# A change to a kernel

A Trainium2 kernel in raw Bass. Each change is traced through the code before it is run; then its result is given, and at the end why.

## The inputs

From the reference program:

~~~python
D_MODEL = 1024
BATCH = 1
SEQ = 512
DEPTH = 2
CHUNK = 64
N_META = 16
N_A_LAYERS = DEPTH // 2
N_B_LAYERS = DEPTH - N_A_LAYERS
D_RNN = 3 * D_MODEL // 2
N_LRU_BLOCKS = 16
LRU_BLOCK = D_RNN // N_LRU_BLOCKS
LRU_C = 8.0
CONV_A_WIDTH = 4
N_FOX_HEADS = 16
FOX_HEAD_DIM = D_MODEL // N_FOX_HEADS
Q_BLOCK = 128
D_FF = ((8 * D_MODEL // 3 + 255) // 256) * 256
CONV_F_WIDTH = 3
DN_ALPHA = (2 * DEPTH) ** 0.25
DN_BETA = (8 * DEPTH) ** -0.25
LN_EPS = 1e-5
SSD_D_INNER = D_MODEL
SSD_HEADDIM = 64
SSD_HEADS = SSD_D_INNER // SSD_HEADDIM
SSD_GROUPS = 2
SSD_STATE = 128
SSD_CONV = 5
SSD_CHUNK = 128
MLSTM_D = D_MODEL
MLSTM_HEADS = 8
MLSTM_HEADDIM = MLSTM_D // MLSTM_HEADS
MLSTM_CHUNK = 128
GLA_HEADS = 4
GLA_DK = D_MODEL // 2
GLA_DV = D_MODEL
GLA_HEAD_DK = GLA_DK // GLA_HEADS
GLA_HEAD_DV = GLA_DV // GLA_HEADS
GLA_RANK = 16
GLA_TAU = 16.0
GLA_CHUNK = 64
FFN_DIM = 11 * D_MODEL // 4
FFN_CONV = 3
NORM_EPS = 1e-6
SSD_XBC = SSD_D_INNER + 2 * SSD_GROUPS * SSD_STATE
def setup_inputs(seed=0):
    out = dict(first_inputs(seed))
    for name, value in second_inputs(seed + 1).items():
        if name != "x":
            out[name + "_2"] = value
    return out
def setup_inputs(seed=0):
    import zlib
    import numpy as np
    out = dict(_drawn_inputs(seed))
    spreads = {}
    factors = {'a_b_r': 25.186, 'a_b_i': 8.0, 'ab_ig_bias_2': 8.0}
    for name, (base, spread) in spreads.items():
        noise = np.random.default_rng([zlib.crc32(name.encode()), seed]).standard_normal(out[name].shape)
        drawn = base * np.exp(spread * noise) if base else spread * noise
        out[name] = jnp.asarray(drawn.astype(out[name].dtype))
    for name, factor in factors.items():
        out[name] = (out[name] * factor).astype(out[name].dtype)
    return out
~~~

## The kernel

This version passes the check below. Parts that the changes do not touch are left out, as marked.

~~~python
from contextlib import ExitStack
import concourse.bass as bass
from concourse import mybir
import numpy as np
F32 = mybir.dt.float32
ALU = mybir.AluOpType
ACT = mybir.ActivationFunctionType
AXX = mybir.AxisListType.X
ds = bass.ds
P = 128
D = 1024
KD = D // P
# ... lines 13 to 15 left out
T2 = SEQ
HALF = T1 // 2
# ... lines 18 to 20 left out
NF = DFF // P
SLOTS = 4
BUFS = 4
# ... lines 24 to 26 left out
UNITS = {}
# ... lines 28 to 31 left out
    UNITS[_name] = _u
    _u += _count
N_UNITS = _u
# ... lines 35 to 47 left out
BODIES, CHUNKS = {}, {}
CHUNK_LAST = []
# ... lines 50 to 52 left out
    BODIES[_name], CHUNKS[_name] = _b, len(CHUNK_LAST)
# ... lines 54 to 59 left out
class Chain:
    def __init__(self, eng, sem):
        self.eng, self.sem, self.n, self.at = eng, sem, 0, 0
# ... lines 63 to 69 left out
        self.at = i * per
    def end(self, trips):
        assert self.n - self.start == self.per, ("per", self.n - self.start)
        self.n += (trips - 1 + self.begin) * self.per
        self.at = 0
def build(nc, x_t, units, cols, gate_w2, out):
    ctx = ExitStack()
    with ctx:
# ... lines 78 to 81 left out
        X = sb("residual", [P, KD, T1])
        Z = sb("stream", [P, KD, T1])
        A = sb("acts", [P, NF, T1])
        W = sb("w_ring", [P, SLOTS, KD, P])
        PAR = sb("params", [P, N_COLS])
        ID = sb("identity", [P, P])
# ... lines 88 to 92 left out
        LOWER = sb("keep_l_ge_s", [P, P])
        UPPER = sb("keep_l_le_s", [P, P])
        NORM_MU = sb("norm_mu", [P, T1])
        NORM_R = sb("norm_r", [P, T1])
        SMALL = sb("small", [P, 192])
        SCR = sb("scratch", [P, 20200])
        PS = ctx.enter_context(nc.psum_tensor("psum", [P, 8, 512], F32))
        PSF = PS[:, :, :].rearrange("p b c -> p (b c)")
        SQ_AT = 0
        def scratch(at, *shape):
            n = int(np.prod(shape))
            v = SCR[:, at:at + n]
            if len(shape) == 2:
                v = v.rearrange("p (a b) -> p a b", a=shape[0])
            if len(shape) == 3:
                v = v.rearrange("p (a b c) -> p a b c", a=shape[0], b=shape[1])
            return v
        def ps_tile(bank, T, rows=P):
# ... lines 111 to 115 left out
        def col(name, k=0, rows=P):
            if isinstance(k, int):
                return PAR[0:rows, COLS[name] + k:COLS[name] + k + 1]
            return PAR[0:rows, ds(k + COLS[name], 1)]
        w_full = [sem(f"w_full{b}") for b in range(SLOTS)]
        w_started = sem("w_started")
        tile_full = sem("tile_full")
        tile_free = sem("tile_free")
# ... lines 124 to 135 left out
        def S(name):
            if name not in sems:
                sems[name] = sem(name)
            return sems[name]
# ... lines 140 to 167 left out
        def weight(q, n):
            return q_sb[:, 4 * q + n - 1, :, :]
        def kept(q, n, H):
            return q_st[:, 4 * q + n - 1, 0:H]
        def quad_bank(q, p, H):
            return PS[:, 3 * q + BANK_OF[p], 0:H]
        def product_done(i, b, p, q, before=0):
            return i * 14 + (14 * (b + 1 - before) + POS[p, q] + 1)
        def weight_ready(i, b, n, q):
            return i * 8 + (8 * b + 4 * q + n)
        def copy_done(i, b, n, q, before=0):
            return i * 8 + (8 * (b + 1 - before) + 2 * (n - 1) + q + 1)
        def add_done(i, b, what, q, before=0):
            return i * 6 + (6 * (b + 1 - before) + 2 * ("11", "22", "12").index(what) + q + 1)
        def moving_ready(chunk, n):
            return 4 * chunk + n
        def out_of(name):
            return {"lru": "lru_out", "fox": "fox_out", "mix": "mix_out", "gla": "gla_out"}.get(name, name)
        def z_ready(name, k):
            last = CHUNK_LAST[CHUNKS[out_of(name)] + {"lru": 1, "fox": 0, "mix": 1, "gla": 0}.get(name, 3)]
            return add_done(0, last - 1 + k // 4, "12", (k // 2) % 2)
        def slot_left(u):
            plain = 0
            for name, first in UNITS.items():
                end = min([x for x in UNITS.values() if x > first], default=N_UNITS)
                if name in BODIES and first <= u < end:
                    body, j = divmod(u - first, 4)
                    b, q = BODIES[name] + body, j // 2
                    if j % 2:
                        return [(q_product, product_done(0, b, 4, q)), (q_weight, weight_ready(0, b, 3, q))]
                    return [(q_product, product_done(0, b, 2, q)), (q_weight, weight_ready(0, b, 4, q))]
                if name == "fox_f" and first <= u < end:
                    return [(fx_product, fx_done(0, 6))]
# ... lines 201 to 212 stand in the diff
        block = ctx.enter_context(nc.Block())
# ... lines 214 to 220 stand in the diff
        TILES["end"] = n
        CH = [(P * q, P) for q in range(SEQ // P)] + [(SEQ, META)]
        STEPS = [(ch, hh) for ch in range(len(CH)) for hh in range(2)]
        NS = len(STEPS)
        FX_STEPS = KD * NS
        fx_q, fx_k = [scratch(1056 * q, 2, T1) for q in range(2)], [scratch(2112 + 1056 * q, 2, T1) for q in range(2)]
# ... lines 227 to 232 left out
        FX_GATES = (64, 0)
        FX_ORDER = (1, 2, 6, 7, 4, 5, 3)
        fx_product, fx_weight, fx_moving = S("fx_product"), S("fx_weight"), S("fx_moving")
        fx_kept, fx_added, fx_turned, fx_values, fx_gate = S("fx_kept"), S("fx_added"), S("fx_turned"), S("fx_values"), S("fx_gate")
        FX_PIECES = (((0, 1), (0, 2)), ((0, 6),), ((0, 7),), ((0, 4), (0, 5)), ((0, 3), (1, 1)), ((1, 2), (1, 6)), ((1, 7),),
                     ((1, 4), (1, 5)), ((1, 3),), ("turn",))
        def fx_done(Q, p):
            return 7 * Q + FX_ORDER.index(p) + 1
        def fx_summed(Q, what):
            return 3 * Q + ("11", "22", "12").index(what) + 1
# ... lines 243 to 256 left out
        def fox_pe(pe, unit, buffer_free, gemm, gemm_tokens, h):
            def product(i, q, p):
                Q = 2 * i + q
                slot = lambda row: unit(UNITS["fox"] + 4 * i, 0, 0, 2 * q + row)
                if p == 1:
                    if Q > 0:
                        pe.wait_ge(fx_kept, fx_state(Q - 1, 4))
# ... lines 264 to 266 left out
                    weights, moving = lambda k: W[:, s, k, :], lambda k: h(k)[:, 0:HALF]
                if p == 2:
                    if Q > 0:
                        pe.wait_ge(fx_added, fx_summed(Q - 1, "12"))
                    s = slot(0)
                    weights, moving = lambda k: W[:, s, 4 + k, :], lambda k: h(4 + k)[:, 0:HALF]
                if p == 6:
                    pe.wait_ge(fx_weight, 4 * Q + 2)
                    pe.wait_ge(fx_moving, 2)
                    pe.wait_ge(fx_kept, fx_state(Q, 1))
                    weights, moving = lambda k: weight(q, 2)[:, k, :], lambda k: fx_tb[:, 1, k, :]
                if p == 7:
                    pe.wait_ge(fx_weight, 4 * Q + 3)
                    pe.wait_ge(fx_moving, 3)
                    pe.wait_ge(fx_kept, fx_state(Q, 2))
                    weights, moving = lambda k: weight(q, 3)[:, k, :], lambda k: fx_tb[:, 2, k, :]
                if p == 4:
                    pe.wait_ge(fx_moving, 4)
                    pe.wait_ge(fx_kept, fx_state(Q, 3))
                    s = slot(1)
                    weights, moving = lambda k: W[:, s, 4 + k, :], lambda k: fx_tb[:, 3, k, :]
                if p == 5:
                    pe.wait_ge(fx_weight, 4 * Q + 1)
                    pe.wait_ge(fx_added, fx_summed(Q, "11"))
                    weights, moving = lambda k: weight(q, 1)[:, k, :], lambda k: fx_tb[:, 0, k, :]
                if p == 3:
                    pe.wait_ge(fx_weight, 4 * Q + 4)
                    pe.wait_ge(fx_added, fx_summed(Q, "22"))
                    weights, moving = lambda k: weight(q, 4)[:, k, :], lambda k: h(4 + k)[:, HALF:T1]
                for k in range(4):
                    if Q == 0 and p in (1, 2):
                        pe.wait_ge(*when("ffn0", "x", (k if p == 1 else 4 + k) + 1))
                    mm = nc.tensor.matmul(fx_bank(p), weights(k), moving(k), start=(p in (1, 2, 5) and k == 0), stop=(k == 3),
                                          skip_group_check=True)
                mm.then_inc(fx_product, 1)
            def turn_values(i):
                pe.wait_ge(fx_kept, fx_state(2 * i + 1, 4))
                pe.wait_ge(fx_added, fx_summed(2 * i + 1, "12"))
# ... lines 305 to 313 left out
            def scores(m):
                i, n, ch, hh, qs, qn, ke = fox_place(m)
                base = fox_scores_at(m)
                if n == 0:
                    pe.wait_ge(fx_kept, fx_state(2 * i, 4))
                    pe.wait_ge(fx_added, fx_summed(2 * i, "12"))
                    pe.wait_ge(S("fx_sel"), 2 * i + 2)
                freed = i * NS if n < 2 else m - 1 if n < 8 else m
                if freed > 0:
                    pe.wait_ge(S("fx_exp"), freed)
                apart(pe)
                for a, b in [(0, min(ke, 512))] + ([(512, ke)] if ke > 512 else []):
                    da = max(a, qs)
                    mm = nc.tensor.matmul(PSF[0:qn, base + a:base + b], fx_q[i % 2][:, hh, qs:ke], fx_k[i % 2][:, hh, a:b], start=True, stop=(da >= b))
                    if da < b:
                        mm = nc.tensor.matmul(PSF[0:qn, base + da:base + b], MASK_ID[0:qn, 0:qn], MASK_ADD[0:qn, da - qs:b - qs],
                                              start=False, stop=True)
                mm.then_inc(S("fx_s"), 1)
            def turn(m):
                i, n, ch, hh, qs, qn, ke = fox_place(m)
                pe.wait_ge(S("fx_share"), m + 1)
                if m >= 2:
                    pe.wait_ge(S("fx_pt"), m - 1)
                apart(pe)
                for kb in range(ch + 1):
                    ks, kn = CH[kb]
                    at = P * kb if kb < 4 else 16
                    mm = nc.tensor.transpose(PS[0:kn, m % 2, at:at + qn], fx_p[0:qn, m % 2, ks:ks + kn], ID[0:qn, 0:qn])
                mm.then_inc(S("fx_tr"), 1)
            def weigh(m):
                i, n, ch, hh, qs, qn, ke = fox_place(m)
                half = slice(64 * hh, 64 * hh + 64)
# ... lines 346 to 374 left out
        def fox_act(act, c, full):
            def keep(i, q, p):
                Q, scale = 2 * i + q, 1.0 if q else 0.125
                n = (1, 6, 7, 4).index(p) + 1
                act.wait_ge(fx_product, fx_done(Q, p))
                if p == 4 and q == 0:
                    for hh in range(2):
                        half = slice(64 * hh, 64 * hh + 64)
# ... lines 383 to 549 left out
        NC4 = T2 // P
# ... lines 551 to 563 left out
        sd_sel = SMALL[:, 120:136]
        SD_PICK = A[:, :, :].rearrange("p n t -> p (n t)")[0:48, 16 * T1:16 * T1 + 2048].rearrange("p (h c) -> p h c", h=16)
        row_g, row_m = (A[0:48, q, 0:T2] for q in (20, 21))
        MIXC = sb("mixer_columns", [P, 2, 4, 48])
        g_cols, fl_cols = (MIXC[:, q, :, :] for q in range(2))
# ... lines 569 to 572 left out
        ML_NEG_M = sb("mlstm_rows", [48, T2])
# ... lines 574 to 588 left out
            pe.wait_ge(tile_free, BUFS + TILES["ssd_pre"])
# ... lines 590 to 595 left out
                    mm = nc.tensor.matmul(PS[:, TILES["ssd_pre"] % 2, 64 * j:64 * j + 64], h(k)[:, P * j:P * j + P], W[:, s, k, 0:64],
                                          start=(k == 0), stop=(k == KD - 1))
# ... lines 598 to 600 left out
            def tile(name, t):
                buffer_free(name, 0, 0, t, 2)
                s = unit(UNITS[name], 0, 0, t)
                gemm((TILES[name] + t) % 2, [(s, 0, KD)], h, T2).then_inc(tile_full, 1)
# ... lines 605 to 614 left out
                tile("ssd_pre", 1 + t)
# ... lines 616 to 630 left out
            tile("ssd_pre", 4)
            tile("ssd", 0)
# ... lines 633 to 636 left out
            tile("ssd", 1)
# ... lines 638 to 646 left out
            tile("ssd", 2)
            turn_x(0)
            tile("ssd", 3)
# ... lines 650 to 655 left out
            tile("ssd", 4)
            turn_x(2)
            tile("ssd", 5)
            turn_x(3)
            tile("ssd", 6)
            turn_x(4)
            tile("ssd", 7)
# ... lines 663 to 668 left out
            tile("ssd", 8)
            turn_x(6)
            tile("ssd", 9)
# ... lines 672 to 696 left out
                    tile("ssd", 10 + n // 2)
            entering(11)
            def decay(hd):
                if hd == 0:
                    pe.wait_ge(S("sd_h"), 12)
                if hd == 1:
                    pe.wait_ge(S("sd_t"), 12)
                if hd >= 2:
                    pe.wait_ge(S("sd_fall"), hd - 1)
                for d in range(2):
                    r = slice(32 * d, 32 * d + 16)
                    mm = nc.tensor.matmul(PS[:, 2 + 2 * (hd % 2) + d, :], SD_PICK[r, hd, :], SD_ROWS[r, :], start=True, stop=True)
                mm.then_inc(S("sd_args"), 1)
# ... lines 710 to 748 left out
        def ssd_act(act, c, full):
# ... lines 750 to 752 left out
            a.activation(mx_raw, PS[:, TILES["ssd_pre"] % 2, 0:256], ACT.Copy).then_inc(tile_free, 1)
# ... lines 754 to 767 left out
                a.activation(A[:, 8 + k, 0:T2], PS[:, (TILES["ssd"] + 8 + k) % 2, :], ACT.Silu).then_inc(tile_free, 1)
# ... lines 769 to 804 left out
            def square(k):
                act.wait_ge(S("sd_out"), k + 1)
                a.activation(sd_sq[k], A[:, k, 0:T2], ACT.Square).then_inc(S("sd_sq"), 1)
            for hd in range(16):
# ... lines 809 to 811 left out
                for d in range(2):
                    for j in range(NC4):
                        at = T2 * d + P * j
# ... lines 815 to 839 left out
        def ssd_dve(dve, c, log1p_of_exp):
# ... lines 841 to 845 left out
            dve.wait_ge(tile_free, BUFS + TILES["ssd_pre"] + 1)
# ... lines 847 to 860 left out
            for q in range(12):
# ... lines 862 to 876 left out
                if q == 9:
# ... lines 878 to 881 left out
                    v.tensor_scalar(ML_NEG_M[0:40, :], row_m[0:40, :], -1.0, None, ALU.mult).then_inc(S("mx_m"), 1)
            dve.wait_ge(S("mx_mp"), 1)
            for d in range(2):
                own = slice(32 * d, 32 * d + 8)
                ins = v.tensor_tensor(fl_cols[:, :, own], quarters(PS[:, 5, 0:256])[:, :, own], mx_cs[:, :, 32 * d + 16:32 * d + 24], ALU.add)
            ins.then_inc(S("mx_fm"), 1)
            def weighted(n):
                g, step, d = SD_BLOCKS[n]
                j = from_chunk(step, d)
                if n % 6 == 0:
                    dve.wait_ge(S("sd_xtc"), 4 * (g + 1))
                if n >= 3:
                    dve.wait_ge(S("sd_s"), n - 2)
                v.tensor_tensor(by_head(sd_xw[:, n % 3, :]), by_head(sd_xt[:, j, T2 * g:T2 * g + T2]), heads_of(w_cols, j, d, g), ALU.mult).then_inc(S("sd_xw"), 1)
            def state(n):
# ... lines 897 to 907 left out
                v.tensor_tensor(now, now, psum, ALU.add).then_inc(S("sd_h"), 1)
# ... lines 909 to 922 left out
            def with_dt(p):
# ... lines 924 to 928 left out
                for d in range(2):
                    at = 32 * d + 2 * p
# ... lines 931 to 937 left out
            def output(p):
# ... lines 939 to 941 left out
                dve.wait_ge(tile_free, BUFS + TILES["ssd"] + 8 + p + 1)
                v.tensor_tensor(y, y, A[:, 8 + p, 0:T2], ALU.mult).then_inc(S("sd_out"), 1)
# ... lines 944 to 952 left out
        def ssd_norm(dve, c):
            v = nc.vector
            for g in range(2):
                dve.wait_ge(S("sd_std"), g + 1)
                c(v.reciprocal(sd_rms[:, g, :], sd_rms[:, g, :]))
                for k in range(4 * g, 4 * g + 4):
                    v.scalar_tensor_tensor(out=A[:, k, 0:T2], in0=A[:, k, 0:T2], scalar=col("ssd_norm", k), in1=sd_rms[:, g, :],
                                           op0=ALU.mult, op1=ALU.mult).then_inc(S("sd_norm"), 1)
        def ssd_pool(pool, c):
            g_ = nc.gpsimd
            pool.wait_ge(q_added, z_ready("ffn1", KD - 1))
            c(g_.tensor_tensor(sd_sel[0:48, :], ID[0:48, 0:16], ID[0:48, 32:48], ALU.add))
            g_.tensor_tensor(AFTER, UPPER[:, :], ID[:, :], ALU.subtract)
            g_.tensor_tensor(PRIOR, LOWER[:, :], ID[:, :], ALU.subtract)
            g_.tensor_copy(SD_PICK, sd_sel[0:48, :].rearrange("p (h o) -> p h o", o=1).to_broadcast([48, 16, P])).then_inc(S("sd_consts"), 1)
        ml_q, ml_k = scratch(0, T2), scratch(512, T2)
        ml_v, ml_o = scratch(1024, NC4, 130), scratch(1544, NC4, P)
        ml_m, ml_d, ml_h = scratch(2056, T2), scratch(2568, 2, NC4, T2), scratch(6664, NC4, P)
        ml_nd, ml_ad, ml_ss, ml_sq = scratch(7176, 2), scratch(7178, 2), scratch(7180, 4), scratch(7184, P)
        def mlstm_tile(pe, unit, buffer_free, gemm, gemm_tokens, h, i, j):
            buffer_free("mlstm", i, 4, j, 2)
            s = unit(UNITS["mlstm"], i, 4, j)
            bank = (TILES["mlstm"] + j) % 2
            if j % 4 < 2:
# ... lines 977 to 1007 stand in the diff
                        js = range(0, t + 1) if d == 0 else range(t, NC4)
                        for j in js:
# ... lines 1010 to 1083 stand in the diff
                    ins = v.tensor_scalar(ml_h[:, t, :], ml_h[:, t, :], ml_ss[:, t:t + 1], None, ALU.mult)
# ... lines 1085 to 1105 stand in the diff
        gl_q, gl_k, gl_v, gl_sr = scratch(0, T2), scratch(512, T2), scratch(1024, NC4, 256), scratch(2048, NC4, 256)
        gl_x, gl_ab, gl_bc = scratch(3072, 2, T2), scratch(4096, 2, T2), scratch(5120, 2, T2)
        gl_qi, gl_ki, gl_ke = scratch(6144, 2, T2), scratch(7168, 2, T2), scratch(8192, 2, T2)
        gl_kt, gl_dec, gl_st = scratch(9216, 2, NC4, P), scratch(10240, 2, NG), scratch(10256, 2, NG, 256)
        gl_att, gl_y, gl_sq, gl_ss = scratch(14352, 2, NC4, GC), scratch(14864, NC4, 256), scratch(15888, NC4, 256), scratch(16912, NC4)
        gl_reset, gl_lr, gl_ws = scratch(17424, 2, T2), scratch(18448, T2), scratch(19472, P)
# ... lines 1112 to 1118 left out
        def gla_pe(pe, unit, buffer_free, gemm, gemm_tokens, h):
            pe.wait_ge(tile_free, BUFS + TILES["gla_pre"])
            s = unit(UNITS["gla_pre"], 0, 0, 0)
            gemm(TILES["gla_pre"] % 2, [(s, 0, KD)], h, T2, 0, 48, ready=lambda k: when("glain", "x", k + 1)).then_inc(tile_full, 1)
            def tile(t):
                buffer_free("gla", 0, 0, t, 2)
                s = unit(UNITS["gla"], 0, 0, t)
                bank = (TILES["gla"] + t) % 2
                if t % 6 >= 2:
                    gemm_tokens(bank, s, h, [(0, P * q, P * q, P) for q in range(NC4)]).then_inc(tile_full, 1)
                else:
                    gemm(bank, [(s, 0, KD)], h, T2).then_inc(tile_full, 1)
# ... lines 1131 to 1147 left out
            for n in range(GLA_HEADS):
# ... lines 1149 to 1169 left out
                pe.wait_ge(tile_free, BUFS + TILES["gla"] + 6 * n + 4)
# ... lines 1171 to 1191 left out
        def gla_act(act, c, full):
# ... lines 1193 to 1195 left out
            a_.activation(gl_lr[0:48, :], PS[0:48, TILES["gla_pre"] % 2, :], ACT.Copy).then_inc(tile_free, 1)
            bank = lambda j: (TILES["gla"] + j) % 2
            def query_key(n):
                full("gla", 0, 0, 6 * n)
                a_.activation(gl_q, PS[:, bank(0), :], ACT.Copy, scale=float(P) ** -0.5).then_inc(tile_free, 1)
                full("gla", 0, 0, 6 * n + 1)
                a_.activation(gl_k, PS[:, bank(1), :], ACT.Copy).then_inc(tile_free, 1)
            def finish(n):
                for a in range(2):
                    act.wait_ge(S("gl_yt"), 2 * n + a + 1)
                    a_.activation(A[:, 2 * n + a, 0:T2], PS[:, 2 + a, :], ACT.Copy, scale=col("gla_norm", 2 * n + a)).then_inc(S("gl_out"), 1)
            query_key(0)
            for n in range(GLA_HEADS):
                act.wait_ge(S("gl_lg"), n + 1)
                for d in range(2):
                    a_.activation(gl_x[:, d, :], PS[:, 2 + d, :], ACT.Identity, bias=col("gate_b", n + 4 * d)).then_inc(S("gl_lx"), 1)
                for d in range(2):
                    act.wait_ge(S("gl_abs"), 2 * n + d + 1)
                    a_.activation(gl_ab[:, d, :], gl_ab[:, d, :], ACT.Exp, scale=-1.0).then_inc(S("gl_ex"), 1)
# ... lines 1215 to 1311 left out
        def _(pe):
            def unit(base, i, per, j):
                u = base + j
                slot = u % SLOTS
                if isinstance(i, int):
                    pe.wait_ge(w_full[slot], 16 * ((u + i * per) // SLOTS + 1))
                else:
                    pe.wait_ge(w_full[slot], i * (16 * (per // SLOTS)) + 16 * (u // SLOTS + 1))
                return slot
# ... lines 1321 to 1349 left out
            def quads(i, b, u0, h, T, chunk, src, ready=None):
                H = T // 2
# ... lines 1352 to 1462 left out
                        def blocks(bank):
                            for b, t, n in parts(T1):
                                for x, (q, k) in enumerate(pieces):
                                    mm = nc.tensor.matmul(PS[:, bank + b, 0:n], W[:, s, q, :], rc[:, k, t:t + n],
                                                          start=(x == 0), stop=(x == len(pieces) - 1))
                                    if o == 2 and b == 1 and x == 0:
                                        mm.then_inc(w_started, 1)
                            return mm
# ... lines 1471 to 1499 left out
        def _(act):
# ... lines 1501 to 1504 left out
            def full(name, i, per, j):
                act.wait_ge(tile_full, i * per + (TILES[name] + j + 1))
            def copies(i, b, T, states=(1, 2, 3)):
                H = T // 2
# ... lines 1509 to 1513 left out
            def down(name, b, T):
                H = T // 2
# ... lines 1516 to 1665 left out
            def moving(chunk, n, h, src, H, T):
                first, second = lambda a, z: src(0, h, a, z), lambda a, z: src(h, 2 * h, a, z)
                t = lambda m: combo(chunk, m, h)[:, :, 0:H]
                if n == 1:
                    if chunk >= 2:
                        dve.wait_ge(q_product, product_done(0, CHUNK_LAST[chunk - 2], 3, 1))
                    ins = v.tensor_tensor(t(1), first(H, T), first(0, H), ALU.subtract)
                if n == 2:
                    dve.wait_ge(q_moving, moving_ready(chunk, 1))
                    ins = v.tensor_tensor(t(2), second(H, T), t(1), ALU.subtract)
                if n == 3:
                    ins = v.tensor_tensor(t(3), second(H, T), first(H, T), ALU.subtract)
                if n == 4:
                    dve.wait_ge(q_moving, moving_ready(chunk, 2))
                    ins = v.tensor_tensor(t(4), second(0, H), t(2), ALU.subtract)
                ins.then_inc(q_moving, 1)
# ... lines 1682 to 1962 left out
    at = [0]
# ... lines 1964 to 2069 left out
        for what, at_, n in (("dt", 0, 16), ("fg", 16, 8), ("ig", 24, 8)):
# ... lines 2071 to 2093 left out
~~~

## The check

Each version is built for the chip and then run in the instruction-level simulator with its race detector on. The run must end, and the outputs must be finite and agree with the reference within bounds. A version can fail by a data race, a semaphore race, a deadlock, NaN or inf, wrong values, a read of memory that it has not written, or a refusal by the build. The simulator fills memory that was never written with NaN and refuses most reads of bytes that still belong to an earlier tile.

## Change 1, to the kernel above

~~~diff
--- before.py
+++ after.py
@@ -201,12 +201,19 @@
                 if name == "fox" and first <= u < end:
                     Q, j = divmod(u - first, 2)
                     return [(fx_product, fx_done(Q, 4 if j else 2)), (fx_weight, 4 * Q + (3 if j else 4))]
+                if name == "mlstm" and first + 3 <= u < end:
+                    i, j = divmod(u - first, 4)
+                    if i == 0:
+                        return [(ml_qk_product, 1)]
+                    if j < 2:
+                        return [(ml_qk_product, ml_qk_done(i - 1, 4 if j else 2)), (ml_qk_weight, 4 * (i - 1) + (3 if j else 4))]
+                    return [(ml_vo_product, ml_vo_done(i, 4 if j == 3 else 2)), (ml_vo_weight, VO_WEIGHT + 4 * i + (3 if j == 3 else 4))]
                 if first <= u < end:
                     following = [x for x, at in UNITS.items() if at == u + 1]
                     if following and following[0] in BODIES:
                         return [(q_product, product_done(0, BODIES[following[0]], 1, 0))]
                     return [(w_started, plain + u - first + 2)]
-                plain += 0 if name in BODIES or name == "fox" else end - first
+                plain += 0 if name in BODIES or name == "fox" else 4 if name == "mlstm" else end - first
         KS = {"lru_out": (8, 4), "fox_out": (8,), "mix_out": (8, 8), "gla_out": (8,)}
         for f in FFNS:
             KS[f] = (8, 8, 6)
@@ -214,7 +221,7 @@
         TILES = {}
         n = 0
         for name, count in [("lru", 48), ("lru_out", 0), ("ffn0", 0), ("fox_f", 1), ("fox", 0), ("fox_out", 0), ("ffn1", 0),
-                            ("ssd_pre", 5), ("ssd", 16), ("mlstm", 32), ("mix_out", 0), ("ffn2", 0),
+                            ("ssd_pre", 5), ("ssd", 16), ("mlstm", 4), ("mix_out", 0), ("ffn2", 0),
                             ("gla_pre", 1), ("gla", 24), ("gla_out", 0), ("ffn3", 0)]:
             TILES[name] = n
             n += count
@@ -977,31 +984,108 @@
                 gemm(bank, [(s, 0, KD)], h, T2).then_inc(tile_full, 1)
             else:
                 gemm_tokens(bank, s, h, [(0, P * q, P * q, P) for q in range(NC4)]).then_inc(tile_full, 1)
+        ML_H = T2 // 2
+        ML_ORDER = (1, 2, 6, 7, 4, 5, 3)
+        ml_qk_product, ml_qk_weight, ml_qk_kept, ml_qk_added = (S("ml_qk_" + x) for x in ("product", "weight", "kept", "added"))
+        ml_vo_product, ml_vo_weight, ml_vo_kept, ml_vo_added, ml_moving = fx_product, fx_weight, fx_kept, fx_added, fx_moving
+        VO_PRODUCT, VO_WEIGHT, VO_KEPT, VO_ADDED, MOVING = 7 * (2 * KD - 1), 4 * (2 * KD - 1), 4 * (2 * KD - 1), 3 * (2 * KD - 1), 4
+        ml_tb = scratch(9648, 4, 4, ML_H)
+        ML_SCALE = float(P) ** -0.5
+        def ml_qk_done(i, p):
+            return i * 7 + (ML_ORDER.index(p) + 1)
+        def ml_vo_done(i, p):
+            return i * 7 + (VO_PRODUCT + ML_ORDER.index(p) + 1)
+        def ml_qk_sum(i, what):
+            return i * 3 + (("11", "22", "12").index(what) + 1)
+        def ml_vo_sum(i, what):
+            return i * 3 + (VO_ADDED + ("11", "22", "12").index(what) + 1)
+        def ml_bank(first, p):
+            return PS[:, first + (p in (2, 5, 3)), 0:ML_H]
         def mlstm_pe(pe, unit, buffer_free, gemm, gemm_tokens, h):
             tile = lambda i, j: mlstm_tile(pe, unit, buffer_free, gemm, gemm_tokens, h, i, j)
-            def head(i, more):
+            def operands(p, q, row):
+                if p == 1:
+                    s = row(0)
+                    return lambda k: W[:, s, k, :], lambda k: h(k)[:, 0:ML_H]
+                if p == 2:
+                    s = row(0)
+                    return lambda k: W[:, s, 4 + k, :], lambda k: h(4 + k)[:, 0:ML_H]
+                if p == 4:
+                    s = row(1)
+                    return lambda k: W[:, s, 4 + k, :], lambda k: ml_tb[:, 3, k, :]
+                if p == 3:
+                    return lambda k: weight(q, 4)[:, k, :], lambda k: h(4 + k)[:, ML_H:T2]
+                n = {5: 1, 6: 2, 7: 3}[p]
+                return lambda k: weight(q, n)[:, k, :], lambda k: ml_tb[:, n - 1, k, :]
+            def query_key(i, p):
+                if p == 1:
+                    pe.wait_ge(S("ml_arg"), i * 8 + 8)
+                if p == 6:
+                    pe.wait_ge(ml_qk_weight, i * 4 + 2)
+                    pe.wait_ge(ml_moving, MOVING + 2)
+                    pe.wait_ge(ml_qk_kept, i * 4 + 1)
+                if p == 7:
+                    pe.wait_ge(ml_qk_weight, i * 4 + 3)
+                    pe.wait_ge(ml_moving, MOVING + 3)
+                    pe.wait_ge(ml_qk_kept, i * 4 + 2)
+                if p == 4:
+                    pe.wait_ge(ml_moving, MOVING + 4)
+                    pe.wait_ge(ml_qk_kept, i * 4 + 3)
+                if p == 5:
+                    pe.wait_ge(ml_qk_weight, i * 4 + 1)
+                    pe.wait_ge(ml_qk_added, ml_qk_sum(i, "11"))
+                if p == 3:
+                    pe.wait_ge(ml_qk_weight, i * 4 + 4)
+                    pe.wait_ge(ml_qk_added, ml_qk_sum(i, "22"))
+                weights, moving = operands(p, 0, lambda r: unit(UNITS["mlstm"], i, 4, 4 + r))
+                for k in range(4):
+                    mm = nc.tensor.matmul(ml_bank(2, p), weights(k), moving(k), start=(p in (1, 2, 5) and k == 0), stop=(k == 3),
+                                          skip_group_check=True)
+                mm.then_inc(ml_qk_product, 1)
+            def values_gate(i, p):
+                if p == 1:
+                    pe.wait_ge(ml_vo_kept, i * 4 + VO_KEPT)
+                if p == 2:
+                    pe.wait_ge(ml_vo_added, i * 3 + VO_ADDED)
+                if p == 6:
+                    pe.wait_ge(ml_vo_weight, i * 4 + (VO_WEIGHT + 2))
+                    pe.wait_ge(ml_vo_kept, i * 4 + (VO_KEPT + 1))
+                if p == 7:
+                    pe.wait_ge(ml_vo_weight, i * 4 + (VO_WEIGHT + 3))
+                    pe.wait_ge(ml_vo_kept, i * 4 + (VO_KEPT + 2))
+                if p == 4:
+                    pe.wait_ge(ml_vo_kept, i * 4 + (VO_KEPT + 3))
+                if p == 5:
+                    pe.wait_ge(ml_vo_weight, i * 4 + (VO_WEIGHT + 1))
+                    pe.wait_ge(ml_vo_added, ml_vo_sum(i, "11"))
+                if p == 3:
+                    pe.wait_ge(ml_vo_weight, i * 4 + (VO_WEIGHT + 4))
+                    pe.wait_ge(ml_vo_added, ml_vo_sum(i, "22"))
+                weights, moving = operands(p, 1, lambda r: unit(UNITS["mlstm"], i, 4, 2 + r))
+                for t in range(2):
+                    for k in range(4):
+                        mm = nc.tensor.matmul(ml_bank(0, p)[:, P * t:P * t + P], moving(k)[:, P * t:P * t + P], weights(k),
+                                              start=(p in (1, 2, 5) and t == 0 and k == 0), stop=(k == 3), skip_group_check=True)
+                mm.then_inc(ml_vo_product, 1)
+            def turn(i):
+                pe.wait_ge(S("ml_hn"), i)
+                for t in range(NC4):
+                    mm = nc.tensor.transpose(PS[:, 6, P * t:P * t + P], ml_h[:, t, :], ID[:, :])
+                mm.then_inc(S("ml_ot"), 1)
+            def head(i, first, last):
                 pe.wait_ge(S("ml_rm"), i + 1)
-                pe.wait_ge(S("ml_out"), i + 1)
+                if not first:
+                    pe.wait_ge(ml_qk_kept, i * 4)
+                    pe.wait_ge(ml_qk_added, i * 3)
                 apart(pe)
                 for d in range(2):
                     mm = nc.tensor.matmul(PS[:, 2 + d, :], ONES[32 * d:32 * d + 8, :], ml_m[32 * d:32 * d + 8, :], start=True, stop=True)
                 mm.then_inc(S("ml_bcast"), 1)
-                tile(i, 2)
-                pe.wait_ge(tile_free, i * 4 + (BUFS + TILES["mlstm"] + 2))
                 def scores(j):
                     if j >= 2:
                         pe.wait_ge(S("ml_w"), i * 8 + 2 * (j - 1))
                     nc.tensor.matmul(PS[:, 4 + j % 2, :], ml_k[:, P * j:P * j + P], ml_q, start=True, stop=True).then_inc(S("ml_s"), 1)
-                scores(0)
-                scores(1)
-                tile(i, 3)
-                scores(2)
-                scores(3)
-                if more:
-                    tile(i, 4)
-                pe.wait_ge(S("ml_w"), i * 8 + 8)
-                pe.wait_ge(tile_free, i * 4 + (BUFS + TILES["mlstm"] + 4))
-                for t in range(NC4):
+                def weighted(t):
                     if t >= 2:
                         pe.wait_ge(S("ml_h"), i * 4 + (t - 1))
                     for d in range(2):
@@ -1010,74 +1094,207 @@
                             mm = nc.tensor.matmul(PS[:, 6 + t % 2, 256 * d:256 * d + 129], ml_d[:, d, j, P * t:P * t + P], ml_v[:, j, 0:129],
                                                   start=(j == js[0]), stop=(j == js[-1]))
                     mm.then_inc(S("ml_num"), 1)
-                if more:
-                    tile(i, 5)
-                pe.wait_ge(S("ml_hn"), i + 1)
-                for t in range(NC4):
-                    mm = nc.tensor.transpose(PS[:, 2, P * t:P * t + P], ml_h[:, t, :], ID[:, :])
-                mm.then_inc(S("ml_ot"), 1)
-            with pe.Fori(0, 7) as i:
-                head(i, True)
-            head(7, False)
+                if first:
+                    tile(i, 2)
+                    pe.wait_ge(tile_free, BUFS + TILES["mlstm"] + 2)
+                    scores(0)
+                    scores(1)
+                    tile(i, 3)
+                    scores(2)
+                    scores(3)
+                    query_key(i, 1)
+                    query_key(i, 2)
+                    query_key(i, 6)
+                    pe.wait_ge(tile_free, BUFS + TILES["mlstm"] + 4)
+                else:
+                    values_gate(i, 1)
+                    values_gate(i, 2)
+                    turn(i)
+                    scores(0)
+                    scores(1)
+                    values_gate(i, 6)
+                    scores(2)
+                    values_gate(i, 7)
+                    scores(3)
+                    values_gate(i, 4)
+                    if not last:
+                        query_key(i, 1)
+                    values_gate(i, 5)
+                    if not last:
+                        query_key(i, 2)
+                    values_gate(i, 3)
+                    if not last:
+                        query_key(i, 6)
+                    pe.wait_ge(ml_vo_added, i * 3 + (VO_ADDED + 3))
+                pe.wait_ge(S("ml_w"), i * 8 + 8)
+                pe.wait_ge(S("ml_out"), i + 1)
+                weighted(0)
+                if not last:
+                    query_key(i, 7)
+                weighted(1)
+                if not last:
+                    query_key(i, 4)
+                    query_key(i, 5)
+                weighted(2)
+                if not last:
+                    query_key(i, 3)
+                weighted(3)
+            head(0, True, False)
+            with pe.Fori(1, 7) as i:
+                head(i, False, False)
+            head(7, False, True)
+            turn(8)
             pe.wait_ge(S("ml_out"), 8 + 1)
             pe.wait_ge(S("sd_norm"), 8)
         def mlstm_act(act, c, full):
             a = nc.scalar
             act.wait_ge(S("ml_ones"), 1)
-            with act.Fori(0, 8) as i:
-                bank = lambda j: (TILES["mlstm"] + j) % 2
-                full("mlstm", i, 4, 0)
-                a.activation(ml_q, PS[:, bank(0), :], ACT.Copy).then_inc(tile_free, 1)
-                full("mlstm", i, 4, 1)
-                a.activation(ml_k, PS[:, bank(1), :], ACT.Copy, scale=float(P) ** -0.5).then_inc(tile_free, 1)
-                for q in range(8):
+            bank = lambda j: (TILES["mlstm"] + j) % 2
+            def keep_qk(i, p, first):
+                act.wait_ge(ml_qk_product, ml_qk_done(i, p))
+                if p == 4:
+                    a.activation(ml_k[:, 0:ML_H], ml_bank(2, p), ACT.Copy, scale=ML_SCALE).then_inc(ml_qk_kept, 1)
+                    return
+                if not first:
+                    act.wait_ge(ml_qk_added, ml_qk_sum(i - 1, {1: "11", 6: "12", 7: "22"}[p]))
+                a.activation(kept(0, ML_ORDER.index(p) + 1 if p == 1 else ML_ORDER.index(p), ML_H), ml_bank(2, p), ACT.Copy,
+                             scale=ML_SCALE if p == 7 else 1.0).then_inc(ml_qk_kept, 1)
+            def keep_vo(i, p):
+                act.wait_ge(ml_vo_product, ml_vo_done(i, p))
+                if p == 4:
+                    a.activation(ml_o[:, 0:2, :], ml_bank(0, p).rearrange("p (j c) -> p j c", j=2), ACT.Copy).then_inc(ml_vo_kept, 1)
+                    return
+                act.wait_ge(ml_vo_added, ml_vo_sum(i - 1, {1: "11", 6: "12", 7: "22"}[p]))
+                a.activation(kept(1, ML_ORDER.index(p) + 1 if p == 1 else ML_ORDER.index(p), ML_H), ml_bank(0, p), ACT.Copy).then_inc(ml_vo_kept, 1)
+            def out(i):
+                act.wait_ge(S("ml_ot"), i)
+                a.activation(A[:, i + 7, 0:T2], PS[:, 6, :], ACT.Copy, scale=col("mlstm_norm", i - 1)).then_inc(S("ml_out"), 1)
+            def head(i, first, last):
+                def decay(q):
                     j, d = divmod(q, 2)
                     lo, hi = rng(d, j)
                     act.wait_ge(S("ml_arg"), i * 8 + (q + 1))
                     a.activation(ml_d[:, d, j, lo:hi], ml_d[:, d, j, lo:hi], ACT.Exp).then_inc(S("ml_exp"), 1)
-                full("mlstm", i, 4, 2)
-                a.activation(ml_v[:, :, 0:P], PS[:, bank(2), :].rearrange("p (j c) -> p j c", j=4), ACT.Copy).then_inc(tile_free, 1)
-                full("mlstm", i, 4, 3)
-                a.activation(ml_o, PS[:, bank(3), :].rearrange("p (j c) -> p j c", j=4), ACT.Sigmoid).then_inc(tile_free, 1)
-                for t in range(NC4):
+                def square(t):
                     act.wait_ge(S("ml_h"), i * 4 + (t + 1))
                     a.activation(ml_sq, ml_h[:, t, :], ACT.Square, accum_out=ml_ss[:, t:t + 1]).then_inc(S("ml_sum"), 1)
                     act.wait_ge(S("ml_sum"), i * 4 + (t + 1))
+                if first:
+                    full("mlstm", 0, 4, 0)
+                    a.activation(ml_q, PS[:, bank(0), :], ACT.Copy).then_inc(tile_free, 1)
+                    full("mlstm", 0, 4, 1)
+                    a.activation(ml_k, PS[:, bank(1), :], ACT.Copy, scale=ML_SCALE).then_inc(tile_free, 1)
+                    for q in range(8):
+                        decay(q)
+                    full("mlstm", 0, 4, 2)
+                    a.activation(ml_v[:, :, 0:P], PS[:, bank(2), :].rearrange("p (j c) -> p j c", j=4), ACT.Copy).then_inc(tile_free, 1)
+                    full("mlstm", 0, 4, 3)
+                    a.activation(ml_o, PS[:, bank(3), :].rearrange("p (j c) -> p j c", j=4), ACT.Sigmoid).then_inc(tile_free, 1)
+                    keep_qk(i, 1, first)
+                else:
+                    for q in range(4):
+                        decay(q)
+                    keep_vo(i, 1)
+                    for q in range(4, 8):
+                        decay(q)
+                    out(i)
+                    keep_vo(i, 6)
+                    keep_vo(i, 7)
+                    keep_vo(i, 4)
+                    if not last:
+                        keep_qk(i, 1, first)
+                    act.wait_ge(ml_vo_added, ml_vo_sum(i, "22"))
+                    act.wait_ge(ml_vo_kept, i * 4 + (VO_KEPT + 4))
+                    a.activation(ml_o, ml_o, ACT.Sigmoid).then_inc(S("ml_gate"), 1)
+                if not last:
+                    keep_qk(i, 6, first)
+                square(0)
+                if not last:
+                    keep_qk(i, 7, first)
+                square(1)
+                if not last:
+                    keep_qk(i, 4, first)
+                square(2)
+                square(3)
                 a.activation(ml_ss, ml_ss, ACT.Sqrt, bias=SMALL[:, 181:182], scale=1.0 / P).then_inc(S("ml_std"), 1)
-                act.wait_ge(S("ml_ot"), i + 1)
-                a.activation(A[:, i + 8, 0:T2], PS[:, 2, :], ACT.Copy, scale=col("mlstm_norm", i)).then_inc(S("ml_out"), 1)
+            head(0, True, False)
+            with act.Fori(1, 7) as i:
+                head(i, False, False)
+            head(7, False, True)
+            out(8)
         def mlstm_dve(dve, c):
             v = nc.vector
             v.memset(ml_v[:, :, P:P + 1], 1.0).then_inc(S("ml_ones"), 1)
-            def head(i, first):
+            def moving_blocks():
+                lower, upper = lambda a, z: Z[:, 0:4, a:z], lambda a, z: Z[:, 4:8, a:z]
+                v.tensor_tensor(ml_tb[:, 0], lower(ML_H, T2), lower(0, ML_H), ALU.subtract).then_inc(ml_moving, MOVING + 1)
+                dve.wait_ge(ml_moving, MOVING + 1)
+                v.tensor_tensor(ml_tb[:, 1], upper(ML_H, T2), ml_tb[:, 0], ALU.subtract).then_inc(ml_moving, MOVING + 1)
+                v.tensor_tensor(ml_tb[:, 2], upper(ML_H, T2), lower(ML_H, T2), ALU.subtract).then_inc(ml_moving, MOVING + 1)
+                dve.wait_ge(ml_moving, MOVING + 3)
+                v.tensor_tensor(ml_tb[:, 3], upper(0, ML_H), ml_tb[:, 1], ALU.subtract).then_inc(ml_moving, MOVING + 1)
+            def add_qk(i, p):
+                n, at = {2: (1, 0), 5: (3, ML_H), 3: (2, ML_H)}[p]
+                dve.wait_ge(ml_qk_product, ml_qk_done(i, p))
+                dve.wait_ge(ml_qk_kept, i * 4 + n)
+                if p == 5:
+                    v.scalar_tensor_tensor(out=ml_k[:, at:at + ML_H], in0=ml_bank(2, p), scalar=ML_SCALE, in1=kept(0, n, ML_H),
+                                           op0=ALU.mult, op1=ALU.add).then_inc(ml_qk_added, 1)
+                else:
+                    v.tensor_tensor(ml_q[:, at:at + ML_H], kept(0, n, ML_H), ml_bank(2, p), ALU.add).then_inc(ml_qk_added, 1)
+            def add_vo(i, p):
+                n, at = {2: (1, 0), 5: (3, 2), 3: (2, 2)}[p]
+                dve.wait_ge(ml_vo_product, ml_vo_done(i, p))
+                dve.wait_ge(ml_vo_kept, i * 4 + (VO_KEPT + n))
+                blocks = lambda ap: ap.rearrange("p (j c) -> p j c", j=2)
+                v.tensor_tensor((ml_o if p == 5 else ml_v)[:, at:at + 2, 0:P], blocks(kept(1, n, ML_H)), blocks(ml_bank(0, p)),
+                                ALU.add).then_inc(ml_vo_added, 1)
+            def head(i, first, last):
                 for q in range(8):
                     j, d = divmod(q, 2)
                     lo, hi = rng(d, j)
                     if q == 0:
                         dve.wait_ge(S("ml_bcast"), i + 1 + 1)
-                    v.tensor_scalar(ml_d[:, d, j, lo:hi], PS[:, 2 + d, lo:hi], g_cols[:, j, ds(i + 32 * d, 1)], 0.0,
+                    v.tensor_scalar(ml_d[:, d, j, lo:hi], PS[:, 2 + d, lo:hi],
+                                    g_cols[:, j, i + 32 * d:i + 32 * d + 1] if isinstance(i, int) else g_cols[:, j, ds(i + 32 * d, 1)], 0.0,
                                     ALU.add, ALU.min).then_inc(S("ml_arg"), 1)
                 if first:
                     ssd_norm(dve, c)
+                else:
+                    add_vo(i, 2)
                 for q in range(8):
                     j, d = divmod(q, 2)
                     lo, hi = rng(d, j)
                     dve.wait_ge(S("ml_mask"), i * 8 + (q + 1))
                     dve.wait_ge(S("ml_s"), i * 4 + (j + 1))
                     v.tensor_tensor(ml_d[:, d, j, lo:hi], ml_d[:, d, j, lo:hi], PS[:, 4 + j % 2, lo:hi], ALU.mult).then_inc(S("ml_w"), 1)
+                if first:
+                    moving_blocks()
+                else:
+                    add_vo(i, 5)
+                if not last:
+                    add_qk(i, 2)
+                if not first:
+                    add_vo(i, 3)
+                    dve.wait_ge(S("ml_gate"), i)
                 for t in range(NC4):
                     bank = 6 + t % 2
                     dve.wait_ge(S("ml_num"), i * 4 + (t + 1))
                     den = [PS[:, bank, 256 * d + P:256 * d + P + 1] for d in range(2)]
                     c(v.tensor_scalar(ml_nd, PS[:, bank, P:P + 257:256], -1.0, None, ALU.mult))
                     for d in range(2):
-                        c(v.scalar_tensor_tensor(out=ml_ad[:, d:d + 1], in0=ml_nd[:, d:d + 1], scalar=fl_cols[:, t, ds(i + 32 * d, 1)],
+                        fl = fl_cols[:, t, i + 32 * d:i + 32 * d + 1] if isinstance(i, int) else fl_cols[:, t, ds(i + 32 * d, 1)]
+                        c(v.scalar_tensor_tensor(out=ml_ad[:, d:d + 1], in0=ml_nd[:, d:d + 1], scalar=fl,
                                                  in1=den[d], op0=ALU.max, op1=ALU.max))
                     c(v.reciprocal(ml_ad, ml_ad))
                     c(v.tensor_scalar(ml_h[:, t, :], PS[:, bank, 0:P], ml_ad[:, 0:1], None, ALU.mult))
                     c(v.scalar_tensor_tensor(out=ml_h[:, t, :], in0=PS[:, bank, 256:256 + P], scalar=ml_ad[:, 1:2], in1=ml_h[:, t, :],
                                              op0=ALU.mult, op1=ALU.add))
                     v.tensor_tensor(ml_h[:, t, :], ml_h[:, t, :], ml_o[:, t, :], ALU.mult).then_inc(S("ml_h"), 1)
+                    if t == 1 and not last:
+                        add_qk(i, 5)
+                    if t == 2 and not last:
+                        add_qk(i, 3)
                 dve.wait_ge(S("ml_std"), i + 1)
                 c(v.reciprocal(ml_ss, ml_ss))
                 for t in range(NC4):
@@ -1085,21 +1302,50 @@
                     if t < NC4 - 1:
                         c(ins)
                 ins.then_inc(S("ml_hn"), 1)
-            head(0, True)
-            with dve.Fori(1, 8) as i:
+            head(0, True, False)
+            with dve.Fori(1, 7) as i:
                 c.loop(i, 4 * (1 + 2 + 1 + 2) + 1 + 3, begin=1)
-                head(i, False)
-            c.end(7)
+                head(i, False, False)
+            c.end(6)
+            head(7, False, True)
         def mlstm_pool(pool, c):
+            g = nc.gpsimd
             pool.wait_ge(S("sd_out"), 8)
-            with pool.Fori(0, 8) as i:
-                pool.wait_ge(S("ml_bcast"), i + 1)
-                nc.gpsimd.tensor_tensor(ml_m[0:40, :], ML_NEG_M[0:40, :], sd_sel[0:40, ds(i, 1)].to_broadcast([40, T2]), ALU.mult).then_inc(S("ml_rm"), 1)
+            def row_maxima(i, before):
+                pool.wait_ge(S("ml_bcast"), before)
+                sel = sd_sel[0:40, i:i + 1] if isinstance(i, int) else sd_sel[0:40, ds(i, 1)]
+                g.tensor_tensor(ml_m[0:40, :], ML_NEG_M[0:40, :], sel.to_broadcast([40, T2]), ALU.mult).then_inc(S("ml_rm"), 1)
+            def weights(i, q, product, done, base):
+                slots = []
+                for r in range(2):
+                    u = UNITS["mlstm"] + 4 + 2 * q + r
+                    slots.append(u % SLOTS)
+                    pool.wait_ge(w_full[u % SLOTS], i * 16 + 16 * (u // SLOTS + 1))
+                if done is not None:
+                    pool.wait_ge(product, done)
+                counter = (ml_qk_weight, ml_vo_weight)[q]
+                row = lambda r, half: W[:, slots[r], 4 * half:4 * half + 4, :]
+                g.tensor_tensor(weight(q, 1), row(1, 0), row(1, 1), ALU.add).then_inc(counter, 1)
+                pool.wait_ge(counter, base + 1)
+                g.tensor_tensor(weight(q, 2), weight(q, 1), row(0, 0), ALU.subtract).then_inc(counter, 1)
+                g.tensor_tensor(weight(q, 3), row(0, 0), row(1, 0), ALU.subtract).then_inc(counter, 1)
+                pool.wait_ge(counter, base + 2)
+                g.tensor_tensor(weight(q, 4), row(0, 1), weight(q, 2), ALU.subtract).then_inc(counter, 1)
+            def head(i, first, last):
                 for q in range(8):
                     j, d = divmod(q, 2)
                     pool.wait_ge(S("ml_exp"), i * 8 + (q + 1))
                     own = ml_d[:, d, j, P * j:P * j + P]
-                    nc.gpsimd.tensor_tensor(own, own, (LOWER, UPPER)[d][:, :], ALU.mult).then_inc(S("ml_mask"), 1)
+                    g.tensor_tensor(own, own, (LOWER, UPPER)[d][:, :], ALU.mult).then_inc(S("ml_mask"), 1)
+                if not last:
+                    row_maxima(i + 1, i + 2)
+                    weights(i, 0, ml_qk_product, None if first else i * 7, i * 4)
+                    weights(i, 1, ml_vo_product, i * 7 + (VO_PRODUCT + 7), i * 4 + (VO_WEIGHT + 4))
+            row_maxima(0, 1)
+            head(0, True, False)
+            with pool.Fori(1, 7) as i:
+                head(i, False, False)
+            head(7, False, True)
         GC = 64
         NG = T2 // GC
         GLA_HEADS = 4
~~~

### Trace

1. The hunks in order.
- `slot_left`: release rule for `mlstm` units from `first + 3`; `plain` counts 4 for `mlstm`.
- `TILES`: `mlstm` goes from 32 to 4.
- Definitions: seven-product scheme. Query/key has its own product, weight, kept and added counters; value/gate reuses `fx_product`, `fx_weight`, `fx_kept`, `fx_added` with offsets, and `ml_moving`, on which `query_key` waits, reuses `fx_moving`. New `ml_tb` at scratch 9648.
- PE: query/key products in banks 2 and 3, value/gate in banks 0 and 1, turn in bank 6; head 0 peeled, loop 1..6, head 7 and a final `turn(8)`.
- ACT: `keep_qk`, `keep_vo`, `out`, in-place sigmoid with `ml_gate`.
- DVE: `moving_blocks`, `add_qk`, `add_vo`, static column indices for peeled heads.
- Pool: `row_maxima` one head ahead, `weights` building combinations of the W slots.

2. Ring release. Unit 4i+j with j<2 feeds `query_key(i-1)`, through `unit(UNITS["mlstm"], i, 4, 4 + r)`. Row 0 is read by products 1 and 2 and by weights 2, 3 and 4; the rule waits for `ml_qk_done(i - 1, 2)` and weight `4 * (i - 1) + 4`. Row 1 is read by weights 1 and 3 and by product 4; the rule waits for product 4 and weight 3. Unit 3 is released by `(ml_qk_product, 1)`, which PE issues after `tile(i, 3)`. The Trainium skill (TensorE) states that matmuls complete in program order, so that closes. The loader itself is left out.

3. Offsets of the reused counters. Fox runs Q = 0..15, so it ends with product 112, weight 64, kept 64, added 48. `VO_PRODUCT` = 105, `VO_WEIGHT` = `VO_KEPT` = 60, `VO_ADDED` = 45. Passes start at i=1: first product 105+7+1 = 113, first weight 65, first kept 65, first sum 49. Last pass i=7: product 3 is 105+49+7 = 161. Pool at i=0 waits for `VO_PRODUCT + 7` = 112 and uses base 64, matching weight 65. All agree. `MOVING` = 4 is the value after fox, whose product 4 waits for `fx_moving` 4.

4. Banks. Do banks 2 and 3 get overwritten while DVE reads the broadcast? `query_key` product 1 waits for `ml_arg` at 8i+8, after the eight reads. The next broadcast waits for `ml_qk_kept` 4i and `ml_qk_added` 3i, so all query/key reads are finished. Banks 0 and 1 hold tiles 2 and 3 of head 0; PE waits for `BUFS + TILES["mlstm"] + 4` before leaving head 0. Bank 6: `turn(i)` waits for `ml_hn` i, and `weighted(0)` waits for `ml_out` i+1, incremented by `out(i)` after its read. These close.

5. Accumulation flags. Value/gate product 1 has `start` only at t=0, k=0. The skill's PSUM page says that clears the bits of the whole bank on the quadrants written, so t=1, k=0 overwrites columns 128..255 and later matmuls add. Products 6, 7 and 4 add to the running sum, and their reads are gated by kept 1, 2, 3. Products 5 and 3 do the same in the other bank after sums "11" and "22". Correct.

6. `ml_o` and `ml_v`. `keep_vo(i, 4)` writes the first half of `ml_o`, `add_vo(i, 5)` the second; the sigmoid waits for sum "22" and kept 4, and DVE waits for `ml_gate` i before the `ml_o` multiplies. `add_vo` of `ml_v` is followed by PE's wait for `VO_ADDED + 3`. At i=1 that is 51 = 48+3; closed.

7. Now `moving_blocks`. Its first instruction is `v.tensor_tensor(ml_tb[:, 0], ...).then_inc(ml_moving, MOVING + 1)`. The second argument of `then_inc` is an amount, as in `.then_inc(ml_qk_added, 1)`. Here it is 5, while the waits use `MOVING + n` as absolute targets. By hand, starting from 4:
- block 0 completes: 9
- block 1 completes: 14
- block 2 completes: 19
- block 3 completes: 24

8. Which waits still order anything? `dve.wait_ge(ml_moving, MOVING + 1)` asks for 5; it is false at 4 and true at 9, so block 1 does follow block 0. `dve.wait_ge(ml_moving, MOVING + 3)` asks for 7 and is already true at 9, before block 1 has signalled. The next instruction computes `ml_tb[:, 3]` from `ml_tb[:, 1]`. The skill's VectorE page says the drain does not make a same-engine read-after-write safe. One instruction, block 2, stands between them, which the page lists as removing the stale read it measured, but no semaphore orders the pair.

9. Does another wait protect PE? Product 6 of `query_key(0, 6)` reads `ml_tb[:, 1]` after three waits: `ml_qk_weight` 2 (Pool), `ml_moving` 6 and `ml_qk_kept` 1 (ACT). The value 9, reached when only block 0 is complete, satisfies 6. The Pool weights depend on W slots, row maxima and masks; the kept value depends on product 1. None follows DVE's write of block 1. DVE may be writing `ml_tb[:, 1]`, 4×256 elements per partition, while PE streams it. This is a cross-engine read-after-write without an ordering edge.

10. Products 7 and 4 of the same pass. Product 7 wants 7 for block 2, and product 4 wants 8 for block 3. Both are also true at 9. The intervening `ml_qk_kept` waits depend only on ACT. `ml_qk_added` of `add_qk(0, 2)` comes after the blocks in DVE order, but product 6 does not wait for it. By product 7, `weighted(0)` has not been held by it either: its waits are `tile_free` at `BUFS + TILES["mlstm"] + 4`, `ml_w` 8 and `ml_out` 1.

11. Is an amount of 5 itself refused? The skill says compute semaphores increment by 1; whether the builder enforces that for an engine instruction cannot be read from the printed lines. That leaves a possible earlier stop in the build. Nothing hangs, since the counter only overshoots and no wait demands more than 8.

12. Remaining places. The Pool chain is sound: weight 2 waits for base+1, weight 4 for base+2. `c.loop(i, ..., begin=1)` with `c.end(6)` covers 1..6. `ml_tb` occupies 9648..13743 of 20200 elements, above `ml_sq` which ends at 7311.

13. Weighing. The counters and banks resolve; the moving-block counter does not. The missing order between block 1 and product 6 holds on every schedule, because the wait for 6 is met by the first increment of 5. Wrong values would be its consequence, but the race detector should speak first. The forecast is a data race on `ml_tb`, with a build refusal of the increment as the lesser alternative.

Verdict before the run: it fails with a data race (chance of passing: 4 in 100).

### Result

The version failed with a data race.

~~~text
RaceCondition: Single-core race (core 0)
READ(scratch) without proper synchronization with prior op WRITE(scratch) which is DVE instruction #1569, but this READ is only synchronized with DVE instructions through #1568.
Prior Instruction I-17009 : DVE TensorTensor out=[dt.float32@scratch_set+10672:[[20200, 128], [1, 1024]]] in=[dt.float32@stream_set+2368:[[4224, 128], [528, 4], [1, 256]], dt.float32@scratch_set+9648:[[20200, 128], [1, 1024]]] op=AluOpType.subtract  update:S[fx_moving]+=5
Current Instruction I-6306 :  PE Matmult wait:S[ml_qk_kept]>=1 out=[dt.float32@psum_set+1024:[[4096, 128], [1, 256]]] in=[dt.float32@scratch_set+10672:[[20200, 128], [1, 256]], dt.float32@scratch_set+14256:[[20200, 128], [1, 128]]] start_tensor_calc=False stop_tensor_calc=False tile_size=(128, 128) tile_position=(0, 0) 
~~~

## Trying a fix

Steps 7 to 9 found this. Instruction #1569, I-17009, is block 1, writing `ml_tb[:, 1]` at scratch 10672 with `fx_moving` += 5; I-6306 is product 6 reading it. Block 0 alone lifts the counter to 9, so the wait for 6 covers only #1568. All four increments must be 1.

~~~diff
--- before.py
+++ after.py
@@ -1228,10 +1228,10 @@
             def moving_blocks():
                 lower, upper = lambda a, z: Z[:, 0:4, a:z], lambda a, z: Z[:, 4:8, a:z]
-                v.tensor_tensor(ml_tb[:, 0], lower(ML_H, T2), lower(0, ML_H), ALU.subtract).then_inc(ml_moving, MOVING + 1)
+                v.tensor_tensor(ml_tb[:, 0], lower(ML_H, T2), lower(0, ML_H), ALU.subtract).then_inc(ml_moving, 1)
                 dve.wait_ge(ml_moving, MOVING + 1)
-                v.tensor_tensor(ml_tb[:, 1], upper(ML_H, T2), ml_tb[:, 0], ALU.subtract).then_inc(ml_moving, MOVING + 1)
-                v.tensor_tensor(ml_tb[:, 2], upper(ML_H, T2), lower(ML_H, T2), ALU.subtract).then_inc(ml_moving, MOVING + 1)
+                v.tensor_tensor(ml_tb[:, 1], upper(ML_H, T2), ml_tb[:, 0], ALU.subtract).then_inc(ml_moving, 1)
+                v.tensor_tensor(ml_tb[:, 2], upper(ML_H, T2), lower(ML_H, T2), ALU.subtract).then_inc(ml_moving, 1)
                 dve.wait_ge(ml_moving, MOVING + 3)
-                v.tensor_tensor(ml_tb[:, 3], upper(0, ML_H), ml_tb[:, 1], ALU.subtract).then_inc(ml_moving, MOVING + 1)
+                v.tensor_tensor(ml_tb[:, 3], upper(0, ML_H), ml_tb[:, 1], ALU.subtract).then_inc(ml_moving, 1)
             def add_qk(i, p):
                 n, at = {2: (1, 0), 5: (3, ML_H), 3: (2, ML_H)}[p]
~~~

From 4 the counter now climbs 5, 6, 7, 8, so each wait of PE and DVE names its own block, and the total of 8 meets the largest wait, so no wait starves. No space changes. The race stopped the run in head 0, so the loop heads, the shared weight and kept buffers and the left-out loader are still untested; the printed waits for them resolve, which makes a pass likely. Chance of passing: 80 in 100.

The patched version failed with a data race.

~~~text
RaceCondition: Single-core race (core 0)
WRITE(scratch) without proper synchronization with prior op READ(scratch) which is PE instruction #5306, but this WRITE is only synchronized with PE instructions through #5301.
Prior Instruction I-6645 :  PE Matmult out=[dt.float32@psum_set+640:[[4096, 128], [1, 128]]] in=[dt.float32@scratch_set+15792:[[20200, 128], [1, 128]], dt.float32@scratch_set+9776:[[20200, 128], [1, 128]]] start_tensor_calc=False stop_tensor_calc=False tile_size=(128, 128) tile_position=(0, 0) 
Current Instruction I-20851 :  PL TensorTensor wait:S[quad_product]>=R[Pool_tmp_20848] out=[dt.float32@scratch_set+15792:[[20200, 128], [1, 512]]] in=[dt.float32@w_ring_set+1024:[[4096, 128], [1, 512]], dt.float32@w_ring_set+1536:[[4096, 128], [1, 512]]] op=AluOpType.add  update:S[quad_weight]++1
~~~

### A second try, on top of the first

The first fault is gone; one it hid shows. The prior read, I-6645, PE #5306, takes `ml_tb[:, 0]` at 9776 and fills column 128 of bank 1: value/gate product 5 at t=1, k=0. Its other operand, 15792, is `weight(1, 1)`: weight(0, 2) was 14256 in the first message, and five steps of 512 back from there and on give 13744 + 2048. I-20851 is Pool's add into it for the next section, likely `mix_out`, under `quad_product`, which no value/gate product raises. Pool's head 7 waits only for `ml_exp`; the bound #5301 is product 4's last matmul, eight matmuls making a product, likely through `slot_left` and the loader. The change set this off by leaving head 7's last `weight(1, n)` readers unawaited. Pool must wait for product 3, count 161, the last reader. `weight(0, n)` is already covered by head 7's `ml_exp`.

~~~diff
--- before.py
+++ after.py
@@ -1347,4 +1347,5 @@
                 head(i, False, False)
             head(7, False, True)
+            pool.wait_ge(ml_vo_product, ml_vo_done(7, 3))
         GC = 64
         NG = T2 // GC
~~~

Product 3 is the last reader of `weight(1, n)`, and matmuls complete in order, so a wait for 105 + 49 + 7 = 161 covers all of head 7. No deadlock is expected: its weights end at 92, built by Pool in head 6, and head 7's masks precede the wait. Kept blocks and banks are guarded by `ml_hn` and `ml_out`. What remains is later sections, not yet run, and numerical agreement. Chance of passing: 84 in 100.

The patched version passed the check.

The run confirms that increments of 1 remove the first race and that one Pool wait for 161 removes the second; it was not run on a chip. Both are cured and the seven-product scheme stays. The wait also holds back Pool's following work on `weight(0, n)`, which needs no such order.

Try 1's "the printed waits for them resolve" was false for `weight(1, n)`. Try 2's "covers all of head 7" is too wide: `weighted` and `turn(8)` follow product 3, though they read no combined weights. `mix_out` and the loader's part were guesses at left-out lines.

## Why change 1 failed

The first fault's rule comes from code and message: a wait orders a reader behind a write only if its target cannot be met without that write's increment or one that is ordered after the write. Before the change `mlstm` had no moving blocks: its tiles multiplied by `h` directly.

The second fault's rule is that a buffer may be overwritten only once its writer is ordered behind every reader: here, with the readers on PE and the writer on Pool, by a wait on the counter that the last reader raises or through a chain of other waits, as head 7's `ml_exp` gives for `weight(0, n)`. Before the change no `mlstm` product read `weight(q, n)`, so a wait on `quad_product` covered the earlier readers. The change gave `weight(1, n)` new readers that count on `fx_product`, and after head 7 the next writer was ordered behind the last of them, products 5 and 3, neither by that counter nor by another wait. The release of a W slot is no substitute: it waits for the readers of the slot, while product 3 reads a combined weight and no slot.

A chip could be harmed by the first race: the skill's overview calls unsynchronized concurrent access a real hazard, and PE may stream the block before DVE has written it. Not run on a chip.

The trace in hindsight. The forecast was right. Steps 7 and 9 decided it.

Step 10 is false in "the intervening `ml_qk_kept` waits depend only on ACT". Product 4 needs kept 3, from `keep_qk(0, 7)`, which ACT issues after `square(0)` and its wait for `ml_h` 1; DVE signals that after all four blocks. Product 7 needs kept 2, before that wait, so its exposure stands (not run separately).

Step 5 is false where it says products 5 and 3 "do the same": product 5 has `start` at k=0, so it overwrites the sum of product 2 in that bank, and only product 3 adds, onto product 5. Its verdict on the flags is not affected.

Step 11's doubt is settled: the build accepted `+=5`. Step 8's missing order between blocks 1 and 3 is gone in the patched version. Step 12 calls the Pool chain sound without asking what Pool writes after head 7; the second run found a race there, on `weight(1, 1)`, and the added wait closes it. Step 13 shares that omission. Step 2 leaves the unprinted loader open.

To carry over. When a semaphore is reused across phases with a base offset, check that the offset stands in the wait targets only and that each `then_inc` amount is the step that the targets count, here one. Then list every wait that the running total meets before its producer has signalled. Where a phase borrows buffers but counts its reads on another semaphore, check that the next writer waits for that semaphore's last count or is ordered behind the last read by another route.
